# A change to a kernel

A Trainium2 kernel in raw Bass. Each change is traced through the code before it is run; then its result is given, and at the end why.

## The inputs

From the reference program:

~~~python
D_MODEL = 1024
BATCH = 1
SEQ = 512
DEPTH = 2
GRID_W = 64
CTX_LEN = 256
EPS = 1e-6
POOL_WINDOWS = (2, 4, 8, 16)
POOL_GROUPS = len(POOL_WINDOWS)
POOL_GROUP_DIM = D_MODEL // 8
POOL_WIDTH = POOL_GROUPS * POOL_GROUP_DIM
SGU_HEADS = 4
SGU_HEAD_DIM = D_MODEL // 8
SGU_WIDTH = SGU_HEADS * SGU_HEAD_DIM
CHUNK = 128
AB_IN = 2 * POOL_WIDTH + 3 * SGU_WIDTH
AB_MIX = POOL_WIDTH + SGU_WIDTH
FNET_HEADS = 4
FNET_HEAD_DIM = D_MODEL // 8
FNET_WIDTH = FNET_HEADS * FNET_HEAD_DIM
MLA_HEADS = 8
QK_NOPE = 64
QK_ROPE = 32
V_DIM = 64
Q_LORA = D_MODEL // 4
KV_LORA = D_MODEL // 8
MLA_WIDTH = MLA_HEADS * V_DIM
CD_IN = 2 * FNET_WIDTH + Q_LORA + KV_LORA + QK_ROPE + MLA_WIDTH
CD_MIX = FNET_WIDTH + MLA_WIDTH
ROPE_AXIS = QK_ROPE // 2
ROPE_BASE = 10000.0
Q_BLOCK = 128
ALPHA = (2 * DEPTH) ** 0.25
BETA = (8 * DEPTH) ** -0.25
N_EVEN = (DEPTH + 1) // 2
N_ODD = DEPTH // 2
DEPTH_2 = 1
MEM_LEN = 256
NEG_INF = -1e30
CONV_WIDTH = 512
CONV_KERNEL = 31
NSA_HEADS = 8
def setup_inputs(seed=0):
    out = dict(first_inputs(seed))
    for name, value in second_inputs(seed + 1).items():
        if name != "x":
            out[name + "_2"] = value
    return out
def setup_inputs(seed=0):
    import zlib
    import numpy as np
    out = dict(_drawn_inputs(seed))
    spreads = {}
    factors = {'ctx': 8.0,
     'c_ctx': 8.0,
     'ab_b_mod': 8.0,
     'ab_pool_scale': 8.0,
     'ab_sgu_b': 8.0,
     'ab_ln_b': 5.016,
     'cd_b_mod': 8.0,
     'cd_q_norm': 8.0,
     'cd_kv_norm': 8.0,
     'cd_w_q_up': 8.0,
     'cd_w_kv_up': 4.739,
     'cd_ln_b': 4.885,
     'mix_norm_g_2': 6.101,
     'conv_dw_b_2': 3.562,
     'conv_ln_g_2': 6.211,
     'conv_ln_b_2': 7.481,
     'cmp_pos_2': 8.0,
     'cmp_b1_2': 8.0,
     'cmp_b2_2': 8.0,
     'mem_q_norm_g_2': 8.0,
     'mem_kv_norm_g_2': 8.0,
     'peer_norm_g_2': 8.0,
     'peer_w_q_2': 4.14,
     'peer_sub_keys_2': 4.157,
     'peer_u_2': 4.603,
     'peer_v_2': 4.144,
     'final_norm_g_2': 2.823}
    for name, (base, spread) in spreads.items():
        noise = np.random.default_rng([zlib.crc32(name.encode()), seed]).standard_normal(out[name].shape)
        drawn = base * np.exp(spread * noise) if base else spread * noise
        out[name] = __import__('jax').numpy.asarray(drawn.astype(out[name].dtype))
    for name, factor in factors.items():
        out[name] = (out[name] * factor).astype(out[name].dtype)
    return out
~~~

## The kernel

This version passes the check below. Parts that the changes do not touch are left out, as marked.

~~~python
import numpy as np
import concourse.bass as bass
from concourse import mybir
from contextlib import ExitStack
D, L, LC, P = 1024, 512, 256, 128
T = L + LC
KC = D // P
EPS = 1e-6
ALPHA = 4 ** 0.25
NEG = -1e30
SEGS = [(0, L), (L, LC)]
POOL_WINDOWS = (2, 4, 8, 16)
# ... lines 13 to 17 left out
ITEMS = 32
N_ROWS = 16 * ITEMS
HL = L // 2
# ... lines 21 to 25 left out
BATCHES = [range(i, i + 2) for i in range(0, N_ROWS - 4, 2)] + [range(i, i + 1) for i in range(N_ROWS - 4, N_ROWS)]
# ... lines 27 to 29 left out
N_BLOCKS = sum(n for _, n in BLOCKS)
FIRST_OF_TWO = sum(n for _, n in BLOCKS[:[name for name, _ in BLOCKS].index("cd_out")])
BLOCK_SLOT = [b if b < 4 else (b - 1) % RING if b < FIRST_OF_TWO else (b - FIRST_OF_TWO + 1) % 2 for b in range(N_BLOCKS)]
N_RING = N_BLOCKS - 4
QUERY_SLOT = BLOCK_SLOT[N_RING - 4]
FREE_SLOT = BLOCK_SLOT[N_RING - 3]
BLOCK_SLOT[N_RING - 2] = 4
BLOCK_SLOT[N_RING - 1] = QUERY_SLOT
VEC_SIZES = [("cond", 16), ("ab_b_mod", 24), ("cd_b_mod", 24), ("pool_scale", 4), ("ab_ln_g", 8), ("ab_ln_b", 8),
             ("cd_ln_g", 8), ("cd_ln_b", 8), ("q_norm", 2), ("kv_norm", 1), ("mix_g", 8), ("memq_g", 8),
             ("memkv_g", 8), ("peer_g", 8), ("conv_w", 4 * TAPS), ("conv_b", 4), ("conv_ln_g", 4), ("conv_ln_b", 4),
             ("cmp_b1", 2), ("cmp_b2", 1), ("inv_freq", 1), ("cmp_valid", 1), ("iota16", 16)]
N_VEC = sum(n for _, n in VEC_SIZES)
# ... lines 43 to 49 stand in the diff
    for b in range(27, 80):
        if b // 8 % 2 == 1 and done < 8 * KC:
# ... lines 52 to 57 left out
MEM_O_END = [min(b for b, (_, last) in MEM_O_AT.items() if last >= KC * (c + 1)) for c in range(8)]
# ... lines 59 to 64 left out
ROW_PLACE = [row_place(i) for i in range(N_ROWS)]
ROW_BEFORE = [max([k for k in range(i) if ROW_PLACE[k] == ROW_PLACE[i]], default=None) for i in range(N_ROWS)]
ROW_USE = [ROW_PLACE[:i + 1].count(ROW_PLACE[i]) for i in range(N_ROWS)]
class Jobs:
# ... lines 69 to 71 left out
    def take(self, bank):
        self.uses[bank] += 1
        return bank, self.uses[bank]
    def turn(self, n, avoid=()):
        out = []
        for _ in range(n):
            while self.next in avoid:
                self.next = (self.next + 1) % 8
            out.append(self.take(self.next))
# ... lines 81 to 84 left out
def build(nc, a, out):
# ... lines 86 to 92 left out
    with ctx:
        def sem(name):
            return ctx.enter_context(nc.semaphore(name))
# ... lines 96 to 99 left out
        ident = ctx.enter_context(nc.sbuf_tensor("ident", [P, P], fp32))
# ... lines 101 to 103 left out
        psum = ctx.enter_context(nc.psum_tensor("psum", [P, 8 * 512], fp32))
        def area(kb, *shape, dt=None):
            n = int(np.prod(shape))
            v = arena[:, int(kb * KB):int(kb * KB) + n]
            if dt is not None:
                v = v.bitcast(dt)
            if len(shape) == 2:
                v = v.rearrange("p (a b) -> p a b", b=shape[1])
            elif len(shape) == 3:
                v = v.rearrange("p (a b c) -> p a b c", b=shape[1], c=shape[2])
            elif len(shape) == 4:
                v = v.rearrange("p (a b c d) -> p a b c d", b=shape[1], c=shape[2], d=shape[3])
            return v
# ... lines 117 to 128 left out
        X = area(48, KC, T)
# ... lines 130 to 167 left out
        NEWTON = ctx.enter_context(nc.sbuf_tensor("newton", [P, 1024], fp32))
# ... lines 169 to 209 left out
        MEMT = X[:, :, L:T]
        MEMSQ = area(108, KC, LC)
        MK = area(32, KC, LC)
        MV = area(40, 2, D)
        HM = area(72, 2, KC, HL)
        SQA = area(72, KC, HL)
        RSM2 = area(120, L)
        RSA = area(169, HL)
# ... lines 218 to 220 left out
        MPT = area(164, 2, 2, HL)
        RSM = area(192, LC)
# ... lines 223 to 231 stand in the diff
        PQ = area(168, 4, HL)
        S4 = area(172, 4, 256)
# ... lines 234 to 239 left out
        DOTS = area(192, N_ROWS)
        GATES = NEWTON[:, 0:N_ROWS].rearrange("p (n k) -> p n k", k=16)
        IDX = NEWTON[:, N_ROWS:2 * N_ROWS].bitcast(i32).rearrange("p (n k) -> p n k", k=16)
        ROW = [area(kb, 2 * D) for kb in ROW_KB]
# ... lines 244 to 255 stand in the diff
        PART = extra[:, 0:512]
        sel = sm(2)
# ... lines 258 to 289 left out
        fsq = sm(4)
        frt = sm(4)
        ftmp = sm(4)
        eps_col = sm(1)
        last_sq = sm(2)
# ... lines 295 to 297 left out
        bank_free = [sem(f"bank_free{b}") for b in range(8)]
        w_full = [sem(f"w_full{s}") for s in range(RING + 2)]
        names = """w_used small_loaded inputs_loaded const_ready fold_ready dve_step cond_ready mod_ab_ready mod_cd_ready
            h1_dve h1_act x_scaled sgu_stats sgu_var sgu_sqrt vn_ready ug_ready ab_const_loaded residual
            centered squared rstd_ready scaled norm_ready h_ready fft_const_loaded mla_const_loaded
# ... lines 303 to 309 stand in the diff
        def bank(j, n=512, lo=0, p0=0, p1=P):
            return psum[p0:p1, j[0] * 512 + lo:j[0] * 512 + lo + n]
        def claim(pe, j):
            if j[1] > 1:
                pe.wait_ge(bank_free[j[0]], j[1] - 1)
        def done(ins, j):
            ins.then_inc(bank_full[j[0]], 1)
        def full(eng, j):
            eng.wait_ge(bank_full[j[0]], j[1])
        def freed(ins, j):
            ins.then_inc(bank_free[j[0]], 1)
        def read_out(eng, jobs):
            last = {}
            for b, n in jobs:
                last[b] = max(n, last.get(b, 0))
            for b, n in last.items():
                eng.wait_ge(bank_free[b], n)
        J = Jobs()
# ... lines 328 to 409 left out
        for jj in range(4):
            j_o2[jj] = J.take(6 + jj % 2)
            j_cs[jj] = J.take(5)
            j_cpt[jj] = J.take(5)
        j_ln_cv_var = J.take(5)
        for i in range(64):
            j_s2[i] = J.take(i % 2)
            j_pt2[i] = J.take(3 + i % 2)
        j_mk += [J.take(2) for _ in range(4)]
        j_mv = [J.take(2)]
        j_ln_cv = [[J.take(2)], [j_ln_cv_var]]
        j_mv += [J.take(2)]
# ... lines 422 to 425 left out
        j_mq = [[J.take(6 + c % 2) for c in range(8)]]
        j_mq.append([J.take(6 + c % 2) for c in range(4)])
        j_s3 = [[J.take(h % 2) for h in range(4)]]
        j_pt3 = [[J.take(2 + h % 2) for h in range(4)]]
        j_o3 = [[J.take(4 + h % 2) for h in range(4)]]
        J.align()
        j_rms_pe = J.turn(1)
        j_mo = [J.turn(8, [j_rms_pe[0][0]])]
# ... lines 434 to 440 stand in the diff
        j_sc = [None, J.take(2)]
        j_y = [[J.take(2 * (t % 2)), J.take(2 * (t % 2) + 1)] for t in range(4)]
        for hp in range(2, HEADS2):
            j_pq.append(J.take(4))
            j_sc.append(J.take(4))
        j_s3.append([J.take(5) for _ in range(4)])
        j_pt3.append([J.take(6) for _ in range(4)])
# ... lines 448 to 455 stand in the diff
            at += n
        block = ctx.enter_context(nc.Block())
        @block.sync
        def _(sp):
            sp.dma_start(vec[:, :], a["vec"]).then_inc(S["small_loaded"], 16)
            sp.dma_start(rows[:, :], a["rows"]).then_inc(S["small_loaded"], 16)
            sp.dma_start(ident[:, :], a["ident"]).then_inc(S["small_loaded"], 16)
            def load(b, slot):
                sp.dma_start(slots[slot].rearrange("p a k m -> p (a k m)"), a["weights"][b, :, :])\
                  .then_inc(w_full[slot], 16)
            def load_queries(m):
                if m:
                    sp.wait_ge(S["pq_used"], m)
                assert HEAD_OF[2 * [n for n in range(8) if load_of(n) == m][-1]] // 2 == QUERY_LOADS[m]
                sp.dma_start(PQW[:, :, :, :].rearrange("p a k m -> p (a k m)"), a["weights"][N_RING + QUERY_LOADS[m], :, :])\
                  .then_inc(S["pq_full"], 16)
            for b in range(N_RING):
                if b == 4:
                    sp.dma_start(X[:, :, :].rearrange("p a b -> p (a b)"), a["xin"]).then_inc(S["inputs_loaded"], 16)
                if b == N_RING - 1:
                    load_queries(0)
                if b >= 4:
                    sp.wait_ge(S["w_used"], max([c for c in range(b) if BLOCK_SLOT[c] == BLOCK_SLOT[b]], default=first_block["out2"] + 1) + 1)
# ... lines 479 to 493 stand in the diff
            mm = nc.tensor.matmul
# ... lines 495 to 517 left out
            def modulation_columns(jobs, job, mod_rows, first, n):
                read_out(pe, jobs)
                pe.wait_ge(S["fold_ready"], 1)
                claim(pe, job)
                for c in range(n):
                    ins = mm(bank(job, 2, 2 * c), mod_rows[:, (first + c) * P:(first + c + 1) * P], sel[:, :], start=True, stop=True)
                done(ins, job)
            def release_block(job):
                pe.wait_ge(bank_full[job[0]], job[1])
                pe.sem_inc(S["w_used"], 1)
# ... lines 528 to 719 left out
            def values1(i):
# ... lines 721 to 732 left out
                if qt == 3:
                    done(ins, jo)
                    pe.wait_ge(bank_full[jo[0]], jo[1])
                    pe.sem_inc(S["pt_used"], 1)
# ... lines 737 to 870 left out
            def values2(p):
                hh, qt, br = ITEMS2[2 * p]
                jo = j_o2[hh // 2]
                last = p % 8 == 7
# ... lines 875 to 881 left out
                if last:
                    done(ins, jo)
                    pe.wait_ge(bank_full[jo[0]], jo[1])
                    pe.sem_inc(S["pt_used"], 1)
# ... lines 886 to 1001 left out
            def mem_o_step(s, first, last):
                for n in range(first, last):
# ... lines 1004 to 1011 left out
                    if k == KC - 1:
                        done(ins, j)
                        if s == 1 and c % 4 == 3:
                            pe.wait_ge(bank_full[j[0]], j[1])
                            pe.sem_inc(S["mem_o_used"], 1)
# ... lines 1017 to 1019 left out
            def token_major(job, src, m0, t):
                claim(pe, job)
                for m in range(4):
                    ins = nc.tensor.transpose(bank(job, P, m * P), src[:, m0 + m, t * P:(t + 1) * P], ident[:, :])
                done(ins, job)
            def query_steps(hp, first, last):
# ... lines 1026 to 1028 left out
                for n in range(first, last):
                    p, k = divmod(n, KC)
# ... lines 1031 to 1034 left out
                    ins = mm(bank(j, HL, HL * p), PQW[:, 2 * (hp % 2) + p, k, :], (HA, HB)[s][:, k, :], start=(k == 0), stop=(k == KC - 1))
                if last == 2 * KC:
                    done(ins, j)
                    if hp % 2 == 1 and m != 3:
                        pe.wait_ge(bank_full[j[0]], j[1])
                        pe.sem_inc(S["pq_used"], 1)
            def key_scores(hp):
# ... lines 1042 to 1044 left out
                for m in range(4):
                    t, p = divmod(m, 2)
# ... lines 1047 to 1049 left out
            def weighted_rows(b):
                for i in BATCHES[b]:
                    n, e = divmod(i, 16)
                    t = ITEM_TILE[n]
                    first = n == TILE_FIRST[t] and e == 0
                    last = n == TILE_LAST[t] and e == 15
# ... lines 1056 to 1066 stand in the diff
                        pe.wait_ge(bank_full[j_y[t][1][0]], j_y[t][1][1])
# ... lines 1068 to 1073 stand in the diff
                        scores3(1, h)
                    if b == ATT_AT[h] + 4:
# ... lines 1076 to 1078 left out
                if b in MEM_O_AT:
                    mem_o_step(1, *MEM_O_AT[b])
# ... lines 1081 to 1089 stand in the diff
                    token_major(j_th[1][b - 92], HB, 4 * q, t)
            def first_queries(t, p):
# ... lines 1092 to 1096 left out
                for k in range(KC):
                    if (t, p) == (0, 0):
                        pe.wait_ge(S["h_ready"], 40 + k + 1)
                    ins = mm(bank(j, P, P * p), PQW[:, p, k, :], HA[:, k, t * P:(t + 1) * P], start=(k == 0), stop=(k == KC - 1))
# ... lines 1101 to 1110 left out
            first_queries(0, 1)
            first_queries(1, 0)
# ... lines 1113 to 1122 stand in the diff
                memory_queries(1, c)
            query_steps(1, 0, 2 * KC)
            key_scores(1)
# ... lines 1126 to 1136 stand in the diff
            def copy_out(j, dst, n=512, func=ACT.Copy, p0=0, p1=P, free=True, lo=0):
                full(act, j)
                ins = fn(dst, bank(j, n, lo, p0, p1), func)
                if free:
                    freed(ins, j)
            def modulation_rows_out(job, b, dst):
                copy_out(job, dst[:, b * 512:(b + 1) * 512])
            def part_out(job, n):
                copy_out(job, PART[:, 0:n], n)
            act.wait_ge(S["small_loaded"], 48)
            act.wait_ge(S["const_ready"], 1)
            fn(cond[:, :, 0:2], vc("cond", 0, 16).rearrange("p (k s) -> p k s", s=2), ACT.Silu).then_inc(S["cond_ready"], 1)
# ... lines 1149 to 1153 left out
            for k in range(KC):
                fn(H[:, k, L:T], X[:, k, L:T], ACT.Identity, bias=mod_ab[:, k, 1:2], scale=mod_ab[:, 8 + k, 1:2])\
# ... lines 1156 to 1158 left out
            for k in range(KC):
                fn(X[:, k, :], X[:, k, :], ACT.Copy, scale=ALPHA).then_inc(S["x_scaled"], 1)
# ... lines 1161 to 1168 left out
            fn(sgu_rstd[:, :], mv[:, :, 1], ACT.Sqrt, bias=eps_col[:, :]).then_inc(S["sgu_sqrt"], 1)
# ... lines 1170 to 1174 left out
            def squares(dst, src, lo, n, kc, ready=None, r0=0):
                for k in range(kc):
                    if ready is not None:
                        act.wait_ge(ready, r0 + k + 1)
                    fn(dst[:, k, lo:lo + n], src[:, k, lo:lo + n], ACT.Square).then_inc(S["squared"], 1)
            def root(j, dst, n):
                read_out(act, [j])
                fn(dst, NEWTON[:, 0:n], ACT.Abs_reciprocal_sqrt).then_inc(S["rooted"], 1)
# ... lines 1183 to 1193 left out
            def modulated(s, lo, n):
                for k in range(KC):
                    act.wait_ge(S["scaled"], KC * s + k + 1)
                    fn(H[:, k, lo:lo + n], X[:, k, lo:lo + n], ACT.Identity, bias=fold_b[:, k, s:s + 1],
                       scale=fold_g[:, k, s:s + 1]).then_inc(S["h_ready"], 1)
# ... lines 1199 to 1207 left out
            for c in range(2):
                fn(CQSQ[c][:, :], CQ[:, c, :], ACT.Square).then_inc(S["lora_sq"], 1)
            fn(LSQ[:, :], CKV[:, :], ACT.Square).then_inc(S["lora_sq"], 1)
            act.wait_ge(S["mem_loaded"], 16)
            for k in range(KC):
                fn(MEMSQ[:, k, :], MEMT[:, k, :], ACT.Square).then_inc(S["mem_sq"], 1)
# ... lines 1214 to 1237 left out
            def soft_exp(i, buf, n, scale, j):
                act.wait_ge(S["p_max"], i + 1)
                ins = fn(buf, bank(j, n), ACT.Exp, bias=nmx[:, i % 8:i % 8 + 1], scale=scale,
                         accum_out=rsum[:, i % 8:i % 8 + 1])
# ... lines 1242 to 1256 left out
            fn(SIN[:, :], ANG[:, :], ACT.Sin).then_inc(S["cos_sin"], 1)
            act.wait_ge(S["angles"], 2)
            fn(COS[:, :], ANK[:, :], ACT.Sin).then_inc(S["cos_sin"], 1)
# ... lines 1260 to 1263 left out
            for k in range(KC):
                act.wait_ge(S["scaled"], 16 + k + 1)
                fn(SQ[:, k, 0:L], X[:, k, 0:L], ACT.Square, bias=vc("cd_ln_b", k), scale=vc("cd_ln_g", k))\
                    .then_inc(S["squared"], 1)
# ... lines 1268 to 1298 left out
            def cmp_exp(jj):
                act.wait_ge(S["cmp_shifted"], jj + 1)
                fn(PC[:, :, 0:N_CMP], PC[:, :, 0:N_CMP], ACT.Exp, scale=0.125).then_inc(S["cmp_exp"], 1)
# ... lines 1302 to 1306 left out
            def exp2(i):
# ... lines 1308 to 1311 left out
                fn(P2[:, i % 4, 0:n], SM[:, i % 4, 0:n], ACT.Exp, bias=nmx[:, i % 8:i % 8 + 1], scale=0.125,
                   accum_out=rsum[:, i % 8:i % 8 + 1]).then_inc(S["p_exp"], 1)
# ... lines 1314 to 1346 left out
            for k in range(KC):
                read_out(act, [j_out2[k]])
                fn(SQ[:, k, 0:L], X[:, k, 0:L], ACT.Square).then_inc(S["squared"], 1)
# ... lines 1350 to 1354 left out
            def exp3(s, h):
# ... lines 1356 to 1358 left out
                for qt in range(2):
                    ins = fn(MP[:, h % 2, qt, :], bank(j, LC, LC * qt), ACT.Exp, bias=nmx[:, c + qt:c + qt + 1], scale=0.0625,
                             accum_out=rsum[:, c + qt:c + qt + 1])
                freed(ins, j)
            def transposed3(s, h):
                copy_out(j_pt3[s][h], MPT[:, h % 2, :, :].rearrange("p a b -> p (a b)"))
            def values_out(s, h):
                j = j_o3[s][h]
                full(act, j)
                freed(fn(MO[:, s, 2 * h:2 * h + 2, :], bank(j).rearrange("p (a b) -> p a b", a=2), ACT.Copy), j)
# ... lines 1369 to 1387 left out
            memory_queries_out(1, 3)
# ... lines 1389 to 1395 stand in the diff
                copy_out(j_pq[hp], PQ[:, 2 * (hp % 2):2 * (hp % 2) + 2, :].rearrange("p a b -> p (a b)"))
# ... lines 1397 to 1400 left out
            def topk_exp(n):
                act.wait_ge(S["topk_max"], n + 1)
                fn(gexp[:, :], best[:, :], ACT.Exp, bias=nbest[:, :], accum_out=gsum[:, :]).then_inc(S["topk_exp"], 1)
            def activate(b):
                rows_ = BATCHES[b]
# ... lines 1406 to 1421 stand in the diff
                    .then_inc(S["fin_sqrt"], 1)
            def second_half(b):
# ... lines 1424 to 1430 left out
                for c in range(8):
                    if b == MEM_O_END[c] + 3:
                        read_out(act, [j_mo[1][c]])
                        if c >= 4:
                            act.wait_ge(S["chunks_summed"], 40 + c - 3)
                        fn(SQB[:, c % 4, :], XB[:, c, :], ACT.Square).then_inc(S["squared"], 1)
                e = MEM_O_END[7]
# ... lines 1438 to 1446 stand in the diff
            def first_query_out(t):
                full(act, j_pq0[t])
                freed(fn(PQ[:, 0:2, t * P:(t + 1) * P], bank(j_pq0[t], 2 * P).rearrange("p (a b) -> p a b", a=2), ACT.Copy), j_pq0[t])
# ... lines 1450 to 1459 stand in the diff
            for c in range(5, 7):
# ... lines 1461 to 1465 left out
            for n in range(ITEMS):
                for q, b in enumerate(ITEM_BATCHES[n]):
                    if (n, q) == (20, 0):
                        for t in range(2):
                            square(t)
                        roots(0, 2)
# ... lines 1472 to 1478 stand in the diff
                        if q == 4:
                            scores_out(n // 2 + 2)
                    if (n, q) == (31, 2):
                        square(2)
# ... lines 1483 to 1491 stand in the diff
                    fn(last_var[:, :], last_sq[:, 0:1], ACT.Identity, bias=eps_col[:, :], scale=1.0 / D).then_inc(S["last_root"], 1)
                    act.wait_ge(S["last_root"], 1)
            fn(last_rstd[:, :], last_sq[:, 1:2], ACT.Abs_reciprocal_sqrt, bias=last_var[:, :], scale=1.0 / D)\
# ... lines 1495 to 1501 stand in the diff
            v = nc.vector
# ... lines 1503 to 1517 left out
            def modulation_sums(job, bias, dst, first, n):
                full(dve, job)
                ins = v.tensor_tensor(dst[:, first:first + n, :], bank(job, 2 * n).rearrange("p (c s) -> p c s", s=2),
                                      vc(bias, first, n).rearrange("p (c o) -> p c o", o=1).to_broadcast([P, n, 2]), ALU.add)
                freed(ins, job)
                read_out(dve, [job])
            def modulation(job, bias, dst, ready, n=24):
                modulation_sums(job, bias, dst, 0, n)
# ... lines 1526 to 1528 left out
            link(v.reduce_sum(sel[:, :], ident[:, :].rearrange("p (q s) -> p s q", s=32)[:, 0:2, :], axis=AX))
# ... lines 1530 to 1598 left out
            dve.sem_inc(S["mod_cd_ready"], 1)
# ... lines 1600 to 1641 left out
            def scale(rs, buf, lo, n, kc):
# ... lines 1643 to 1645 left out
            def rms_apply(rs, gain, src, dst, n, kc=KC):
                for k in range(kc):
                    v.scalar_tensor_tensor(out=dst[:, k, 0:n], in0=src[:, k, 0:n], scalar=vc(gain, k), in1=rs,
                                           op0=ALU.mult, op1=ALU.mult).then_inc(S["h_ready"], 1)
                counts["h"] += kc
# ... lines 1651 to 1697 left out
            def row_max(i, j, n, scale):
# ... lines 1699 to 1701 left out
                v.tensor_scalar(nmx[:, c:c + 1], mx[:, c:c + 1], -scale, None, ALU.mult).then_inc(S["p_max"], 1)
# ... lines 1703 to 1755 left out
            for k in range(KC):
                dve.wait_ge(S["squared"], 24 + k + 1)
# ... lines 1758 to 1852 left out
            for p in range(32):
# ... lines 1854 to 1873 left out
                if p == 24:
                    scale(RS2[:, :], CACC, 0, L, 4)
            j = j_o2[3]
            full(dve, j)
            freed(v.tensor_copy(OATT[:, 3, :], bank(j)), j)
            for c in range(8):
                j = j_out2[c]
                full(dve, j)
                freed(v.tensor_tensor(X[:, c, 0:L], bank(j), X[:, c, 0:L], ALU.add), j)
                dve.wait_ge(S["squared"], 36 + c + 1)
                add_chunk(SUM2[:, :], SQ[:, c, 0:L], c == 0)
            invert(j_rms_mq[0], RSM2[:, :], D)
            for s in range(2):
                for k in range(KC):
                    v.scalar_tensor_tensor(out=HM[:, s, k, :], in0=X[:, k, HL * s:HL * s + HL], scalar=vc("memq_g", k),
# ... lines 1889 to 1905 left out
                normalise3(0, h)
# ... lines 1907 to 1917 stand in the diff
                        row_max3(1, h)
                    if b == ATT_AT[h] + 3:
                        normalise3(1, h)
                for c in range(8):
                    j = j_mo[1][c]
                    if b == MEM_O_END[c] + 2:
# ... lines 1924 to 1926 left out
                        freed(v.tensor_tensor(XB[:, c, :], bank(j, HL), XB[:, c, :], ALU.add), j)
                    if b == MEM_O_END[c] + 4:
                        dve.wait_ge(S["squared"], 52 + c + 1)
# ... lines 1930 to 1932 left out
                if b == e + 6:
                    full(dve, j)
                    freed(v.tensor_scalar(VARB[:, :], bank(j, HL), 1.0 / D, EPS, ALU.mult, ALU.add), j)
# ... lines 1936 to 1941 left out
                if e + 9 <= b < e + 11:
                    for k in range(4 * (b - e - 9), 4 * (b - e - 8)):
                        v.scalar_tensor_tensor(out=HB[:, k, :], in0=XB[:, k, :], scalar=vc("peer_g", k), in1=RSB[:, :],
# ... lines 1945 to 1976 left out
            def experts(n):
# ... lines 1978 to 1986 left out
                chained(v.tensor_scalar(GATES[:, n, :], gexp[:, :], gsum[:, :], None, ALU.mult), n)
# ... lines 1988 to 1993 left out
            def dots(b):
                for i in BATCHES[b]:
                    dve.wait_ge(row_full[ROW_PLACE[i]], 16 * ROW_USE[i])
                    u = ROW[ROW_PLACE[i]][:, 0:D]
                    v.tensor_tensor_reduce(out=u, in0=u, in1=HNT[ITEM_TILE[i // 16]][:, :], scale=1.0, scalar=0.0,
                                           op0=ALU.mult, op1=ALU.add, accum_out=DOTS[:, i:i + 1]).then_inc(S["u_dotted"], 1)
            def weigh(b):
                i, k = BATCHES[b][0], len(BATCHES[b])
                n, e = divmod(i, 16)
# ... lines 2003 to 2031 stand in the diff
                    if n + 2 < ITEMS and q == 5:
                        best_pairs(n + 2)
# ... lines 2034 to 2062 stand in the diff
            def load(dst, name, ready):
                pool.dma_start(dst, a[name]).then_inc(S[ready], 16)
# ... lines 2065 to 2112 left out
            load(flat2(SUBK[:, :, :]), "sub_keys", "subk_loaded")
            read_out(pool, j_out2)
# ... lines 2115 to 2121 stand in the diff
                    pool.wait_ge(S["idx_ready"], n + 1)
                if ROW_BEFORE[i] is not None:
                    pool.wait_ge(S["row_used"], ROW_BEFORE[i] + 1)
                else:
# ... lines 2126 to 2138 stand in the diff
                                     in_offset=bass.IndirectOffsetOnAxis(ap=IDX[:, n, e:e + 1], axis=0))\
                 .then_inc(row_full[ROW_PLACE[i]], 16)
# ... lines 2141 to 2147 left out
def constants():
# ... lines 2149 to 2152 left out
        lo, hi = np.clip(t - w // 2, 0, L), np.clip(t + w - w // 2, 0, L)
# ... lines 2154 to 2163 left out
    for base in (0, 64):
        for i in range(32):
            angle = ((t // 64) if i < 16 else (t % 64)).astype(f) * inv[i % 8]
            rope[base + i, 0], rope[base + i, 1] = np.cos(angle), np.sin(angle)
            first = i % 16 < 8
            swap[base + (i + 8 if first else i - 8), i] = -1.0 if first else 1.0
    nsa_swap = np.zeros((P, P), f)
    inv_freq = np.zeros((P, 1), f)
    for g in range(2):
        for i in range(16):
            first = i < 8
# ... lines 2175 to 2264 left out
~~~

## The check

Each version is built for the chip and then run in the instruction-level simulator with its race detector on. The run must end, and the outputs must be finite and agree with the reference within bounds. A version can fail by a data race, a semaphore race, a deadlock, NaN or inf, wrong values, a read of memory that it has not written, or a refusal by the build. The simulator fills memory that was never written with NaN and refuses most reads of bytes that still belong to an earlier tile.

## Change 1, to the kernel above

~~~diff
--- before.py
+++ after.py
@@ -43,7 +43,7 @@
 ITEM_TILE = [2 * (n // 16) + n % 2 for n in range(ITEMS)]
 TILE_FIRST = [min(n for n in range(ITEMS) if ITEM_TILE[n] == t) for t in range(4)]
 TILE_LAST = [max(n for n in range(ITEMS) if ITEM_TILE[n] == t) for t in range(4)]
-ROW_KB = [48, 56, 64, 72, 80, 16 * FREE_SLOT, 16 * FREE_SLOT + 8, 40, 160, 176, 184, 32, 96, 112]
+ROW_KB = [48, 56, 64, 72, 80, 16 * FREE_SLOT, 16 * FREE_SLOT + 8, 40, 160, 176, 184, 32, 96, 16 * QUERY_SLOT]
 ATT_AT = [8, 11, 14, 17]
 def mem_o_steps():
     out, done = {}, 0
@@ -223,9 +223,9 @@
         HA = area(96, KC, HL)
         HB = area(104, KC, HL)
         XB = area(112, KC, HL)
-        HTT_A, HTT_B = area(120, 2, D), area(16 * QUERY_SLOT, 2, D)
+        XA = area(120, KC, HL)
         HNT_A, HNT_B = area(144, 2, D), area(16 * QUERY_SLOT + 8, 2, D)
-        HTT = [HTT_A[:, 0, :], HTT_A[:, 1, :], HTT_B[:, 0, :], HTT_B[:, 1, :]]
+        TOKEN = [(XA, XA, XB, XB)[t][:, :, t % 2 * P:(t % 2 + 1) * P] for t in range(4)]
         HNT = [HNT_A[:, 0, :], HNT_A[:, 1, :], HNT_B[:, 0, :], HNT_B[:, 1, :]]
         PQW = area(128, 4, KC, P)
         SUBK = area(152, 16, P)
@@ -244,12 +244,12 @@
         FING = HNT[1]
         JUNK = HNT[0]
         LAST_G = HNT[2]
+        LAST_OUT = HNT[3]
         W2 = area(88, 2, P)
         W2R = area(89, 2, P)
         CAND = area(90, 16, 16)
         CANDR = area(91, 256)
         EQ = area(92, 16, 16)
-        DIAG = [area(93 + i / 2, P) for i in range(4)]
         mod_ab = sm(48).rearrange("p (c s) -> p c s", s=2)
         mod_cd = sm(48).rearrange("p (c s) -> p c s", s=2)
         cond = extra[:, 0:8 * 32].rearrange("p (k s) -> p k s", s=32)
@@ -303,7 +303,7 @@
             lora_sq lora_ready k_rope_ready p_max p_ready pt_used nsa_const_loaded pos_loaded angles cos_sin rooted
             uc_ready conv_pad conv_tap conv_y cmp_exp cmp_first cmp_ready cmp_pt_used mix_conv
             mem_loaded mem_sq mem_ready subk_loaded fin_loaded idx_ready select_step topk_max topk_exp u_dotted
-            gelu_done wgt_ready diag_ready y_full y_free fin_sq fin_sqrt fin_ready
+            gelu_done wgt_ready row_scaled x_turned y_out tok_ready fin_sq fin_sqrt fin_ready
             out_stored pq_full pq_used mem_o_used xb_ready chunks_summed last_sum last_sq last_root last_gain sgu_biased ug_biased row_used p_exp cmp_shifted mask_loaded""".split()
         S = {n: sem(n) for n in names}
         row_full = [sem(f"row_full{i}") for i in range(len(ROW_KB))]
@@ -434,7 +434,6 @@
         j_mq[1] += [J.take(5)]
         j_pq0 = [J.take(4), J.take(6)]
         j_sc0 = [J.take(1), J.take(2)]
-        j_tx = [[J.take(k) for k in (0, 3, 5, 7)]]
         j_th = [[J.take(k) for k in (4, 6, 0, 3)]]
         j_mq[1] += [J.take(k) for k in (7, 5, 7)]
         j_pq = [None, J.take(4)]
@@ -448,8 +447,8 @@
         j_o3.append([J.take(7) for _ in range(4)])
         j_mo.append([J.take(5 + c % 2) for c in range(8)])
         j_rms_pe.append(J.take(7))
-        j_tx.append([J.take(k) for k in (5, 6, 5, 6)])
         j_th.append([J.take(k) for k in (7, 5, 6, 7)])
+        j_turn = [[J.take(5), J.take(6)] for _ in range(4)]
         first_block, at = {}, 0
         for name, n in BLOCKS:
             first_block[name] = at
@@ -479,15 +478,15 @@
                 load(b, BLOCK_SLOT[b])
             for m in range(1, 5):
                 load_queries(m)
-            sp.wait_ge(S["y_free"], 2)
+            sp.wait_ge(S["u_dotted"], N_ROWS // 2)
             sp.dma_start(FING[:, :], a["final_g"]).then_inc(S["fin_loaded"], 16)
             for m in range(5, 7):
                 load_queries(m)
             for t in range(3):
                 sp.wait_ge(S["fin_ready"], t + 1)
-                sp.dma_start(out[t * P:(t + 1) * P, :], HTT[t][:, :]).then_inc(S["out_stored"], 16)
+                sp.dma_start(out[t * P:(t + 1) * P, :].rearrange("t (k d) -> t k d", k=KC), TOKEN[t]).then_inc(S["out_stored"], 16)
             sp.wait_ge(S["fin_ready"], 5)
-            sp.dma_start(out[3 * P:4 * P, :], HTT[3][:, :]).then_inc(S["out_stored"], 16)
+            sp.dma_start(out[3 * P:4 * P, :], LAST_OUT).then_inc(S["out_stored"], 16)
             sp.wait_ge(S["out_stored"], 64)
         @block.tensor
         def _(pe):
@@ -1056,11 +1055,12 @@
                     if first:
                         for q in range(2):
                             claim(pe, j_y[t][q])
-                    pe.wait_ge(row_full[ROW_PLACE[i]], 16 * ROW_USE[i])
-                    pe.wait_ge(S["diag_ready"], i + 1)
+                    pe.wait_ge(S["row_scaled"], i + 1)
                     for q in range(2):
-                        ins = mm(bank(j_y[t][q]), DIAG[i % 4], ROW[ROW_PLACE[i]][:, D + 512 * q:D + 512 * q + 512],
-                                 start=first, stop=last)
+                        for m in range(4):
+                            lo = D + (4 * q + m) * P
+                            ins = mm(bank(j_y[t][q], P, m * P), ROW[ROW_PLACE[i]][:, lo:lo + P], ident[:, :],
+                                     start=(first and m == 0), stop=last, is_transpose=True, skip_group_check=True)
                         if last:
                             done(ins, j_y[t][q])
                     if last:
@@ -1068,6 +1068,23 @@
                         pe.sem_inc(S["row_used"], 1)
                     else:
                         ins.then_inc(S["row_used"], 1)
+            def turn_x(t):
+                for q in range(2):
+                    claim(pe, j_turn[t][q])
+                    for m in range(4):
+                        ins = mm(bank(j_turn[t][q], P, m * P), TOKEN[t][:, 4 * q + m, :], ident[:, :],
+                                 start=(m == 0), stop=False, is_transpose=True, skip_group_check=True)
+                    ins.then_inc(S["x_turned"], 1)
+            def turn_y(t):
+                for q in range(2):
+                    if t == 3 and q == 0:
+                        pe.wait_ge(S["last_sum"], 1)
+                    else:
+                        pe.wait_ge(S["y_out"], 2 * t + q + (t < 3))
+                    for m in range(4):
+                        ins = mm(bank(j_turn[t][q], P, m * P), TOKEN[t][:, 4 * q + m, :], ident[:, :],
+                                 start=False, stop=True, is_transpose=True, skip_group_check=True)
+                    done(ins, j_turn[t][q])
             def second_half(b):
                 for h in range(4):
                     if b == ATT_AT[h]:
@@ -1081,9 +1098,6 @@
                 e = MEM_O_END[7]
                 if b == e + 4:
                     chunk_sum(j_rms_pe[1], SUMB[:, :], HL, 48)
-                if e + 5 <= b < e + 9:
-                    t, q = divmod(b - e - 5, 2)
-                    token_major(j_tx[1][b - e - 5], XB, 4 * q, t)
                 if 92 <= b < 96:
                     t, q = divmod(b - 92, 2)
                     pe.wait_ge(S["h_ready"], 56)
@@ -1113,10 +1127,7 @@
             pe.wait_ge(S["subk_loaded"], 16)
             first_scores(0)
             first_queries(1, 1)
-            token_major(j_tx[0][0], X, 0, 0)
             first_scores(1)
-            for m in range(1, 4):
-                token_major(j_tx[0][m], X, 4 * (m % 2), m // 2)
             for m in range(4):
                 token_major(j_th[0][m], HA, 4 * (m % 2), m // 2)
             for c in range(5, 8):
@@ -1126,11 +1137,16 @@
             for n in range(ITEMS):
                 for q, b in enumerate(ITEM_BATCHES[n]):
                     weighted_rows(b)
+                    if n in TILE_LAST and q == 4:
+                        turn_x(ITEM_TILE[n])
+                    if n - 1 in TILE_LAST and q == 0:
+                        turn_y(ITEM_TILE[n - 1])
                     if n % 2 == 0 and n // 2 + 2 < HEADS2:
                         query_steps(n // 2 + 2, 2 * q, 2 * q + 2)
                     if n % 2 == 1 and q == 2 and n // 2 + 2 < HEADS2:
                         key_scores(n // 2 + 2)
                     second_half(b)
+            turn_y(3)
         @block.scalar
         def _(act):
             fn = nc.scalar.activation
@@ -1389,7 +1405,7 @@
             values_out(0, 3)
             for k in range(KC):
                 read_out(act, [j_mo[0][k]])
-                fn(SQA[:, k, :], X[:, k, 0:HL], ACT.Square).then_inc(S["squared"], 1)
+                fn(SQA[:, k, :], XA[:, k, :], ACT.Square).then_inc(S["squared"], 1)
             root(j_rms_pe[0], RSA[:, :], HL)
             memory_queries_out(1, 4)
             def query_out(hp):
@@ -1406,16 +1422,32 @@
                 act.wait_ge(S["u_dotted"], rows_[-1] + 1)
                 x = DOTS[:, rows_[0]:rows_[-1] + 1]
                 fn(x, x, ACT.Gelu_apprx_tanh).then_inc(S["gelu_done"], 1)
-            def diagonals(b):
+            def scale_rows(b):
                 act.wait_ge(S["wgt_ready"], b + 1)
                 for i in BATCHES[b]:
-                    if i >= 4:
-                        act.wait_ge(S["row_used"], i - 3)
                     n, e = divmod(i, 16)
-                    fn(DIAG[i % 4], ident[:, :], ACT.Copy, scale=GATES[:, n, e:e + 1]).then_inc(S["diag_ready"], 1)
+                    v_row = ROW[ROW_PLACE[i]][:, D:2 * D]
+                    fn(v_row, v_row, ACT.Copy, scale=GATES[:, n, e:e + 1]).then_inc(S["row_scaled"], 1)
+            def token_part(t, q):
+                return TOKEN[t][:, 4 * q:4 * q + 4, :]
+            def quarters(job):
+                return bank(job).rearrange("p (a b) -> p a b", b=P)
+            def y_out(t, first=0):
+                for q in range(first, 2):
+                    full(act, j_y[t][q])
+                    act.wait_ge(S["x_turned"], 2 * t + q + 1)
+                    fn(token_part(t, q), quarters(j_y[t][q]), ACT.Copy).then_inc(S["y_out"], 1)
+                    act.wait_ge(S["y_out"], 2 * t + q + 1 - first)
+                    act.sem_inc(bank_free[j_y[t][q][0]], 1)
+            def token_out(t):
+                for q in range(2):
+                    full(act, j_turn[t][q])
+                    freed(fn(token_part(t, q), quarters(j_turn[t][q]), ACT.Copy), j_turn[t][q])
+                read_out(act, j_turn[t])
+                act.sem_inc(S["tok_ready"], 1)
             def square(t):
-                act.wait_ge(S["y_free"], t + 1)
-                fn(JUNK[:, :], HTT[t][:, :], ACT.Square, accum_out=fsq[:, t:t + 1]).then_inc(S["fin_sq"], 1)
+                fn(JUNK[:, :].rearrange("p (a b) -> p a b", b=P), TOKEN[t], ACT.Square, accum_out=fsq[:, t:t + 1])\
+                    .then_inc(S["fin_sq"], 1)
                 act.wait_ge(S["fin_sq"], t + 1)
             def roots(first, last):
                 fn(frt[:, first:last], fsq[:, first:last], ACT.Sqrt, bias=eps_col[:, :], scale=1.0 / D)\
@@ -1438,9 +1470,6 @@
                 if b == e + 7:
                     read_out(act, [j_rms_pe[1]])
                     fn(RSB[:, :], VARB[:, :], ACT.Abs_reciprocal_sqrt).then_inc(S["rooted"], 1)
-                if e + 8 <= b < e + 12:
-                    t, q = divmod(b - e - 8, 2)
-                    copy_out(j_tx[1][b - e - 8], HTT[2 + t][:, 512 * q:512 * q + 512])
                 if 94 <= b < 98:
                     t, q = divmod(b - 94, 2)
                     copy_out(j_th[1][b - 94], HNT[2 + t][:, 512 * q:512 * q + 512])
@@ -1450,10 +1479,7 @@
             first_query_out(0)
             copy_out(j_sc0[0], S4[:, 0, :], 256)
             first_query_out(1)
-            copy_out(j_tx[0][0], HTT[0][:, 0:512])
             copy_out(j_sc0[1], S4[:, 1, :], 256)
-            for m in range(1, 4):
-                copy_out(j_tx[0][m], HTT[m // 2][:, 512 * (m % 2):512 * (m % 2) + 512])
             for m in range(4):
                 copy_out(j_th[0][m], HNT[m // 2][:, 512 * (m % 2):512 * (m % 2) + 512])
             topk_exp(0)
@@ -1472,7 +1498,11 @@
                     activate(b)
                     if n + 2 < ITEMS and q == 5:
                         topk_exp(n + 2)
-                    diagonals(b)
+                    scale_rows(b)
+                    if n - 1 in TILE_LAST and q == 0:
+                        y_out(ITEM_TILE[n - 1])
+                    if n - 1 in TILE_LAST and q == 1:
+                        token_out(ITEM_TILE[n - 1])
                     if n % 2 == 1 and n // 2 + 2 < HEADS2:
                         if q == 1:
                             query_out(n // 2 + 2)
@@ -1483,9 +1513,10 @@
                         roots(2, 3)
                     second_half(b)
             fn(spare_col[:, :], eps_col[:, :], ACT.Abs_reciprocal_sqrt)
+            y_out(3, 1)
             for q in range(2):
-                act.wait_ge(S["last_sum"], q + 1)
-                fn(JUNK[:, 512 * q:512 * q + 512], HTT[3][:, 512 * q:512 * q + 512], ACT.Square, accum_out=last_sq[:, q:q + 1])\
+                full(act, j_turn[3][q])
+                fn(JUNK[:, 512 * q:512 * q + 512], bank(j_turn[3][q]), ACT.Square, accum_out=last_sq[:, q:q + 1])\
                     .then_inc(S["last_sq"], 1)
                 act.wait_ge(S["last_sq"], q + 1)
                 if q == 0:
@@ -1495,7 +1526,7 @@
                 .then_inc(S["last_root"], 1)
             act.wait_ge(S["fin_sqrt"], 3)
             act.wait_ge(S["last_gain"], 2)
-            fn(HTT[3][:, 512:D], LAST_G[:, 512:D], ACT.Copy, scale=frt[:, 3:4]).then_inc(S["fin_ready"], 1)
+            fn(LAST_OUT[:, 512:D], LAST_G[:, 512:D], ACT.Copy, scale=frt[:, 3:4]).then_inc(S["fin_ready"], 1)
         @block.vector
         def _(dve):
             steps = [0]
@@ -1907,11 +1938,11 @@
             for c in range(8):
                 j = j_mo[0][c]
                 full(dve, j)
-                freed(v.tensor_tensor(X[:, c, 0:HL], bank(j, HL), X[:, c, 0:HL], ALU.add), j)
+                freed(v.tensor_tensor(XA[:, c, :], bank(j, HL), X[:, c, 0:HL], ALU.add), j)
                 dve.wait_ge(S["squared"], 44 + c + 1)
                 add_chunk(SUMA[:, :], SQA[:, c, :], c == 0)
             invert(j_rms_pe[0], RSA[:, :], D, HL)
-            rms_apply(RSA[:, :], "peer_g", X, HA, HL)
+            rms_apply(RSA[:, :], "peer_g", XA, HA, HL)
             def second_half(b):
                 for h in range(4):
                     if b == ATT_AT[h] + 2:
@@ -2003,29 +2034,23 @@
                 dve.wait_ge(S["gelu_done"], b + 1)
                 gate = GATES[:, n, e:e + k]
                 v.tensor_tensor(gate, gate, DOTS[:, i:i + k], ALU.mult).then_inc(S["wgt_ready"], 1)
-            def add_y(t):
-                for q in range(2):
-                    full(dve, j_y[t][q])
-                freed(v.tensor_tensor(HTT[t][:, 0:512], HTT[t][:, 0:512], bank(j_y[t][0]), ALU.add), j_y[t][0])
-                freed(v.tensor_tensor(HTT[t][:, 512:D], HTT[t][:, 512:D], bank(j_y[t][1]), ALU.add), j_y[t][1])
-                read_out(dve, j_y[t])
-                dve.sem_inc(S["y_free"], 1)
             def finish(k, first, last):
                 r = slice(first, last)
                 dve.wait_ge(S["fin_sqrt"], k + 1)
+                dve.wait_ge(S["tok_ready"], last)
                 link(v.reciprocal(frt[:, r], frt[:, r]))
                 link(v.tensor_scalar(fsq[:, r], fsq[:, r], 1.0 / D, EPS, ALU.mult, ALU.add))
                 link(newton(frt[:, r], fsq[:, r], ftmp[:, r]))
                 for t in range(first, last):
-                    v.scalar_tensor_tensor(out=HTT[t][:, :], in0=HTT[t][:, :], scalar=frt[:, t:t + 1], in1=FING[:, :],
-                                           op0=ALU.mult, op1=ALU.mult).then_inc(S["fin_ready"], 1)
+                    v.scalar_tensor_tensor(out=TOKEN[t], in0=TOKEN[t], scalar=frt[:, t:t + 1],
+                                           in1=FING[:, :].rearrange("p (a b) -> p a b", b=P), op0=ALU.mult, op1=ALU.mult).then_inc(S["fin_ready"], 1)
             select(0)
             select(1)
-            read_out(dve, j_th[0] + j_tx[0])
+            read_out(dve, j_th[0])
             for n in range(ITEMS):
                 for q, b in enumerate(ITEM_BATCHES[n]):
                     if (n, q) == (16, 0):
-                        read_out(dve, j_th[1] + j_tx[1])
+                        read_out(dve, j_th[1])
                     dots(b)
                     if n + 2 < ITEMS and q in (1, 3):
                         best_keys(n + 2, q // 2)
@@ -2034,29 +2059,26 @@
                     if n + 2 < ITEMS and q == 7:
                         experts(n + 2)
                     weigh(b)
-                    if q == 1 and n - 1 in TILE_LAST:
-                        add_y(ITEM_TILE[n - 1])
                     if (n, q) == (20, 3):
                         dve.wait_ge(S["fin_loaded"], 16)
                         finish(0, 0, 2)
                     if (n, q) == (31, 4):
                         finish(1, 2, 3)
                     second_half(b)
+            full(dve, j_y[3][0])
+            dve.wait_ge(S["x_turned"], 7)
+            v.tensor_copy(TOKEN[3][:, 0:4, :], bank(j_y[3][0]).rearrange("p (a b) -> p a b", b=P)).then_inc(S["last_sum"], 1)
             for q in range(2):
                 half = slice(512 * q, 512 * q + 512)
-                full(dve, j_y[3][q])
-                v.tensor_tensor(HTT[3][:, half], HTT[3][:, half], bank(j_y[3][q]), ALU.add).then_inc(S["last_sum"], 1)
-            for q in range(2):
-                half = slice(512 * q, 512 * q + 512)
-                dve.wait_ge(S["last_sum"], q + 1)
-                v.tensor_tensor(LAST_G[:, half], HTT[3][:, half], FING[:, half], ALU.mult).then_inc(S["last_gain"], 1)
+                full(dve, j_turn[3][q])
+                v.tensor_tensor(LAST_G[:, half], bank(j_turn[3][q]), FING[:, half], ALU.mult).then_inc(S["last_gain"], 1)
             dve.wait_ge(S["last_root"], 2)
             link(v.scalar_tensor_tensor(out=fsq[:, 3:4], in0=last_sq[:, 1:2], scalar=1.0 / D, in1=last_var[:, :],
                                         op0=ALU.mult, op1=ALU.add))
             link(newton_small(frt[:, 3:4], last_rstd[:, :], fsq[:, 3:4], ftmp[:, 3:4]))
             dve.sem_inc(S["fin_sqrt"], 1)
             dve.wait_ge(S["last_gain"], 2)
-            v.tensor_scalar(HTT[3][:, 0:512], LAST_G[:, 0:512], frt[:, 3:4], None, ALU.mult).then_inc(S["fin_ready"], 1)
+            v.tensor_scalar(LAST_OUT[:, 0:512], LAST_G[:, 0:512], frt[:, 3:4], None, ALU.mult).then_inc(S["fin_ready"], 1)
         @block.gpsimd
         def _(pool):
             g = nc.gpsimd
@@ -2115,7 +2137,7 @@
             for c in range(KC):
                 g.tensor_copy(XB[:, c, :], X[:, c, HL:L]).then_inc(S["xb_ready"], 1)
             pool.wait_ge(S["xb_ready"], KC)
-            read_out(pool, j_tx[0])
+            read_out(pool, j_mo[0])
             for i in range(N_ROWS):
                 n, e = divmod(i, 16)
                 if e == 0:
@@ -2126,13 +2148,12 @@
                     kb = ROW_KB[ROW_PLACE[i]]
                     if kb in (40, 160):
                         full(pool, j_o3[1][3])
-                    elif kb == 80 or kb < 32:
+                    elif kb == 80 or kb in (16 * FREE_SLOT, 16 * FREE_SLOT + 8):
                         pool.wait_ge(S["w_used"], N_RING - 2)
-                    elif kb in (176, 184):
+                    elif kb in (176, 184) or kb == 16 * QUERY_SLOT:
                         pool.wait_ge(S["mem_o_used"], 2)
-                    elif kb in (32, 112):
+                    elif kb == 32:
                         pool.wait_ge(S["h_ready"], 56)
-                        read_out(pool, j_tx[1])
                     elif kb == 96:
                         full(pool, j_sc[7])
                 g.indirect_dma_start(out=ROW[ROW_PLACE[i]][:, :], out_offset=None, in_=a["peer_uv"],
~~~

### Trace

1. The hunks in order:
- `ROW_KB`: place 13 moves from 112 to `16 * QUERY_SLOT`.
- `HTT_A`/`HTT_B` go; `XA = area(120, KC, HL)` and the `TOKEN` views of `XA`/`XB` appear.
- `LAST_OUT = HNT[3]` is added and `DIAG` goes.
- Semaphores become `row_scaled x_turned y_out tok_ready`.
- `j_tx` goes; `j_turn` takes banks 5 and 6 four times.
- SP: the `final_g` wait becomes `u_dotted`; stores read `TOKEN`/`LAST_OUT`.
- PE: `weighted_rows` transposes scaled rows into `j_y`; `turn_x`/`turn_y` are new; the `j_tx` transposes go.
- ACT: squares read `XA`; `scale_rows`, `y_out` and `token_out` are new; `square` and the tail read other sources.
- DVE: `j_mo[0]` sums go to `XA`; `add_y` goes; `finish` and the tail are rewritten.
- Pool: the `j_tx` waits become `j_mo[0]`, and place conditions change.

2. Space. `XA` is 8 x 256 x 4 = 8192 bytes, 120 to 128. It meets `RSM2` (120 to 122), read by DVE for `HM` before DVE writes `XA`. `PQW` begins at 128. `XB` is 112 to 120, no longer a row place. Row 13 covers the first 8 KiB of the query slot and `HNT_B` the last 8. Areas named in left-out lines cannot be checked. The old `HTT_A` used the same bytes, though it was first written later.

3. Does the row at `16 * QUERY_SLOT` overwrite weights? Block N_RING-1 sits in that slot. Pool waits `mem_o_used` 2, which PE increments at c = 3 and c = 7 of s = 1, each after `bank_full`. Block readers in the printed code have finished by then. `row_place` is left out; the former condition for this place, which includes `h_ready` 56 at e+9 to e+10, comes later than the new one. No new cycle is visible.

4. Early gathers: `j_tx[0]` used to protect X. Now `read_out(pool, j_mo[0])` waits for the DVE sums that read X into `XA`. Row 72 meets `SQA`, still read by `add_chunk` afterwards. The first gather also needs `idx_ready` 1, produced by DVE's item 0 selection after `add_chunk` and `rms_apply`. That wait closes the suspicion.

5. Row scaling. PE lost its `row_full` wait. DVE `dots(b)` waits `row_full`, `weigh(b)` increments `wgt_ready`, ACT waits `wgt_ready` b+1 and scales in place, and PE waits `row_scaled` i+1. At i = 0 that is 1, at i = 256 it is 257, at i = 511 it is 512. Pool reuses a place on `row_used`, incremented by the last of eight transposes; the Trainium skill's TensorE page says MATMULs complete in program order. The chain covers the ACT write too.

6. PSUM accumulation in `j_y`. For the first row, m = 0 has `start` and clears the bank over all four quadrants; m = 1..3 meet clear bits and overwrite. Later rows have `start=False` and add. Would a transpose refuse to add? The skill's PSUM page says that of 1- and 2-byte elements and says an fp32 transpose sets the bits; these are fp32. The output is y transposed, d on partitions. Each `[P,128]` block fits: 4 x 128 x 4 = 2048 bytes per bank.

7. Turning. `turn_x(0)` runs at n = 14, q = 4, with `x_turned` 1 and 2. ACT `y_out(0)` at n = 15, q = 0 waits `j_y[0]` full and `x_turned` 1, 2, then overwrites `TOKEN[0]` with y. PE `turn_y(0)` at n = 15 waits `y_out` 1, 2 and adds y onto x in banks 5 and 6. Layout: chunk 4q+m goes to columns m*128 of bank q, giving token-major x + y. Nothing printed uses banks 5 or 6 between; `j_th[1]` ends around b = 97, while this is b = 116.

8. Counts. Tile 1 uses `y_out` 3 and 4. Tile 2 uses 5 and 6 at n = 31. For t = 3, q = 1 ACT reaches 7 and waits 6+1+1-1 = 7; PE waits 6+1+0 = 7. For q = 0 PE waits `last_sum` 1. `claim` of `j_turn[3]` at n = 31, q = 4 needs `token_out(2)`, run by ACT at q = 1, which needs `turn_y(2)` at PE q = 0. `j_y[2]` at n = 16 needs `y_out(0)` at n = 15. No cycle appears.

9. `TOKEN` overwrites. `token_out(t)` writes part q after `full(j_turn[t][q])`, so PE has finished reading that part. It then waits both frees before `tok_ready`. `finish(0,0,2)` waits 2 and `finish(1,2,3)` waits 3. `square` comes later on ACT, after completed copies. SP stores after `fin_ready` with matching `[128,8,128]` shapes.

10. `final_g` into `HNT[1]`: could tile 1 still read it? Tile 1's last item is n = 15, whose last row is 255; `u_dotted` 256 covers it. `LAST_OUT` is `HNT[3]`: DVE's last dots precede its write, and ACT's half waits `last_gain` 2. `fin_ready` reaches 3 and then 5.

11. The tail. DVE copies `j_y[3][0]` (bank 2) while ACT `y_out(3, 1)` copies bank 3: different banks. Then PE completes `j_turn[3][0]` in bank 5 and `j_turn[3][1]` in bank 6. ACT does:
`full(act, j_turn[3][q])`, then `fn(JUNK..., bank(j_turn[3][q]), ACT.Square, ...)`.
DVE does:
`full(dve, j_turn[3][q])`, then `v.tensor_tensor(LAST_G[:, half], bank(j_turn[3][q]), FING...)`.
Is anything between these two reads? ACT next waits only `last_sq`, its own count. DVE waits only `bank_full`. Neither waits for the other until `last_root` (DVE) and `fin_sqrt` 3 (ACT), after the reads. Both start on one `bank_full[5]` increment, over the same 128 partitions and 512 columns. Before the change both engines read `HTT[3]` in SBUF, where this is harmless.

12. Are two reads harmless in PSUM? The skill's PSUM page states that ScalarE-read with VectorE-read on one bank and quadrant raises `PSUM_COLLISION`, and that colliding readers mostly get wrong data. Could timing separate them? For q = 0 ACT must first have finished `y_out(3, 1)`, a 512-column copy of bank 3. PE's q = 0 turn waits for DVE's comparable bank 2 copy, so the two engines become ready near each other, and each read lasts hundreds of nanoseconds. For q = 1, PE itself waits on `y_out` 7, and both engines then head for bank 6. No semaphore keeps them apart.

13. Weighing. Layout, counts, row reuse and slot reuse close. The remaining fault is the unordered pair of reads of banks 5 and 6 by ACT and DVE at the end: a PSUM bank conflict. It is certain that nothing orders them; overlap is very likely. The doubt is whether the check reports a read against a read, since plain memory semantics give the right values. The forecast is a bank conflict in the tail, with a pass the main alternative.

Verdict before the run: it fails with a data race (chance of passing: 45 in 100).

### Result

The version failed with a data race.

~~~text
PsumBankConflict: PSUM bank conflict (core 0): Activation READ(psum) and the earlier DVE READ(psum) both use PSUM bank 5, partitions 0-31, and nothing orders them: the earlier instruction is DVE instruction #3433 and engine Activation is only synchronized with DVE instructions through #3432.
Prior Instruction I-17701 : DVE TensorTensor wait:S[bank_full5]>=54 out=[dt.float32@arena_set+2048:[[49984, 128], [1, 512]]] in=[dt.float32@psum_set+2560:[[4096, 128], [1, 512]], dt.float32@arena_set+37888:[[49984, 128], [1, 512]]] op=AluOpType.mult  update:S[last_gain]++1
Current Instruction I-12191 : ACT Activation wait:S[bank_full5]>=54 out=[dt.float32@arena_set+36864:[[49984, 128], [1, 512]], dt.float32@small_set+940:[[976, 128], [1, 1]]] in=[dt.float32@psum_set+2560:[[4096, 128], [1, 512]], 0, 1, 0] func=ActivationFunctionType.Square  update:S[last_sq]++1
~~~

## Trying a fix

Steps 11 and 12 found this. The message's DVE `TensorTensor` and ACT `Square` both wait only `bank_full5` >= 54 before reading bank 5; bank 6 has the same gap. DVE must wait for the square's `last_sq` count, which already exists and needs nothing from DVE's reads.

~~~diff
--- before.py
+++ after.py
@@ -2072,4 +2072,5 @@
                 half = slice(512 * q, 512 * q + 512)
                 full(dve, j_turn[3][q])
+                dve.wait_ge(S["last_sq"], q + 1)
                 v.tensor_tensor(LAST_G[:, half], bank(j_turn[3][q]), FING[:, half], ALU.mult).then_inc(S["last_gain"], 1)
             dve.wait_ge(S["last_root"], 2)
~~~

ACT raises `last_sq` to 1 after its bank 5 read and to 2 after its bank 6 read, so DVE follows on each bank. ACT needs no `last_gain` before both squares, so no cycle appears. The remaining risk is a fault hidden behind the first: the last stores, or values from the accumulating transposes, whose counts and layout hold in the printed code. A pass is likely. Chance of passing: 88 in 100.

The patched version passed the check.

The run confirms that the added wait closes the conflict and that no further fault was hidden behind it; it was not made on a chip. This is a real cure with no more order than needed: it gives up only ACT and DVE reading one bank together, while ACT may still read bank 6 as DVE reads bank 5. By the printed code the opposite order would also do, ACT's squares waiting for `last_gain`, but it was not run. Bank 6 was not tested alone.

## Why change 1 failed

The deciding rule is on the Trainium skill's PSUM page: two engines on one bank and quadrant must be ordered, reads against reads included. A common wait on PE's count orders each reader after PE and neither after the other. Before the change both engines read `HTT[3]` in SBUF, so the rule did not reach these lines.

On a chip. Overlapping reads would do harm: the page reports `PSUM_COLLISION` and mostly wrong data for colliding readers. Not run on a chip.

The trace in hindsight. The forecast was right; steps 11 and 12 decided it. Two side remarks are loose, and neither touches the forecast. Step 5 says that the last of eight transposes increments `row_used`, but for the last row of each tile PE does so with `pe.sem_inc` after a wait on `bank_full`. Step 1 says that Pool's `j_tx` waits become `j_mo[0]`, but only the `j_tx[0]` wait does; the `j_tx[1]` wait is dropped. Recounted: `y_out` reaches 7 for tile 3, `turn_x(0)` falls at b = 14 * 8 + 4 = 116, and a bank holds 4 * 128 * 4 = 2048 bytes. The result settles step 13's doubt whether the check reports two reads. Step 4 leans on where `idx_ready` is posted and step 3 on `row_place`, both left out. The patched version differs only by the new wait, so its simulator run supports their closings, and step 6's adding transposes too. The same conflict on bank 6, named in step 12 for q = 1, was not reported by the message, and the added wait covers it as well.

To carry over. When a change moves an operand shared by ScalarE and VectorE from SBUF to PSUM, look for an order, direct or through other engines, between the two engines' accesses to that bank and quadrant, reads included and whichever columns they touch; a common wait on the producer does not order them.
